# A change to a kernel

A Trainium2 kernel in raw Bass. Each change is traced through the code before it is run; then its result is given, and at the end why.

## The inputs

From the reference program:

~~~python
D_MODEL = 1024
BATCH = 1
SEQ = 256
DEPTH = 2
DEC_BATCH = 8
DEC_SEQ = 4
PAST_LEN = 1024
PAGE_SIZE = 128
HEAD_DIM = 64
LRU_WIDTH = D_MODEL // 2
LRU_BLOCKS = 8
LRU_BLOCK_W = LRU_WIDTH // LRU_BLOCKS
LRU_C = 8.0
CONV_W = 4
SWA_HEADS = (D_MODEL // 2) // HEAD_DIM
SWA_KV_HEADS = 2
SWA_GROUP = SWA_HEADS // SWA_KV_HEADS
SWA_WINDOW = 128
EVEN_MIX = LRU_WIDTH + SWA_HEADS * HEAD_DIM
DIL_WINDOWS = (128, 512, 2048)
DIL_RATES = (1, 4, 16)
N_DIL = 3
DIL_HEADS = 8
ODD_IN = N_DIL * 3 * DIL_HEADS * HEAD_DIM
ODD_MIX = DIL_HEADS * HEAD_DIM
BAND_BLOCK = 128
N_EXPERTS = 64
N_EXPERT_GROUPS = 8
TOPK_GROUPS = 4
TOP_K = 8
D_EXPERT = 256
D_SHARED = 256
ROUTED_SCALE = 2.5
MOE_BLOCK = 128
LN_EPS = 1e-5
DEEPNORM_ALPHA = (2 * DEPTH) ** 0.25
DEEPNORM_BETA = (8 * DEPTH) ** -0.25
N_EVEN = (DEPTH + 1) // 2
N_ODD = DEPTH // 2
kernel_name = 'hybrid_lru_swa_dilated_moe_step'
F32 = jnp.float32
~~~

The reference program's inputs, by name, type and shape:

~~~text
x_prompt: float32 [1, 256, 1024]
x_sample: float32 [8, 4, 1024]
state_lru_h: float32 [1, 8, 512]
state_lru_conv: float32 [1, 8, 3, 512]
cache_swa_kv: float32 [1, 8, 128, 2, 2, 64]
cache_dil1_kv: float32 [1, 8, 128, 2, 8, 64]
cache_dil2_kv: float32 [1, 8, 512, 2, 8, 64]
cache_dil3_kv: float32 [1, 8, 1024, 2, 8, 64]
w_in_even: float32 [1, 1024, 1792]
conv_w: float32 [1, 4, 512]
conv_b: float32 [1, 512]
w_rgate: float32 [1, 8, 64, 64]
b_rgate: float32 [1, 512]
w_igate: float32 [1, 8, 64, 64]
b_igate: float32 [1, 512]
lru_lambda: float32 [1, 512]
swa_sinks: float32 [1, 8]
w_out_even: float32 [1, 1024, 1024]
w_in_odd: float32 [1, 1024, 4608]
w_out_odd: float32 [1, 512, 1024]
ln1_g: float32 [2, 1024]
ln1_b: float32 [2, 1024]
ln2_g: float32 [2, 1024]
ln2_b: float32 [2, 1024]
w_router: float32 [2, 1024, 64]
router_bias: float32 [2, 64]
w_exp_gate: float32 [2, 64, 1024, 256]
w_exp_up: float32 [2, 64, 1024, 256]
w_exp_down: float32 [2, 64, 256, 1024]
w_sh_gate: float32 [2, 1024, 256]
w_sh_up: float32 [2, 1024, 256]
w_sh_down: float32 [2, 256, 1024]
~~~

## The kernel

This version passes the check below. Parts that the changes do not touch are left out, as marked.

~~~python
from contextlib import ExitStack
import numpy as np
import concourse.bass as bass
from concourse import mybir
# ... lines 5 to 10 stand in the diff
P = 128
D = 1024
NC = D // P
NPR, NSA = 256, 32
NT = NPR + NSA
NTP = 3 * P
NB, TS = 8, 4
ROWS = (P, P, NSA)
HD = 64
NH = 8
NE = 64
DE = 256
CAP = 64
WINDOWS = (0, 42, 86, 128)
REGION = 192
# ... lines 26 to 29 left out
BANK = 512
# ... lines 31 to 36 left out
LRU_TILES = 4
CONVW = 4
SEQ_S = CONVW - 1 + TS
XRW = CONVW - 1 + NPR + NB * SEQ_S
CW = XRW - (CONVW - 1)
# ... lines 42 to 84 left out
    before = (g8[None, :] < g8[:, None]).astype(np.float32).reshape(1, 64)
# ... lines 86 to 111 left out
        self.eng, self.sem, self.n = eng, sem, 0
# ... lines 113 to 118 left out
def build(nc, a, o):
    ctx = ExitStack()
    with ctx:
        def sb(name, shape, dt=F32):
            return ctx.enter_context(nc.sbuf_tensor(name, shape, dt))
        def sem(name):
            return ctx.enter_context(nc.semaphore(name))
        def per_layer(name):
            return [sem(f"{name}_{layer}") for layer in range(2)]
        ps = ctx.enter_context(nc.psum_tensor("ps", [P, 8, BANK], F32))
# ... lines 129 to 134 stand in the diff
        gb = sb("gb", [P, 2, D])
        stats = sb("stats", [P, 3, 8])
        ident, tri, ones = (square[:, i * P:(i + 1) * P] for i in range(3))
        turn_b = sb("turn_b", [P, 2, 3, P + 6], BF16)
        valid, invalid = misc[:, 0:3], misc[:, 3:6]
        thresholds = misc[:, 6:6 + PASSES]
        slots_narrow, slots_wide, starts = (misc[:, 6 + PASSES + 64 * k:6 + PASSES + 64 * k + 64] for k in range(3))
        row_slot = misc[:, MISC - NH - 66:MISC - NH - 65]
# ... lines 143 to 148 stand in the diff
            for name, shape in sizes:
                n = int(np.prod(shape))
                v = arena[:, at:at + n]
                if len(shape) == 2:
                    v = v.rearrange("p (a b) -> p a b", b=shape[1])
                elif len(shape) == 3:
                    v = v.rearrange("p (a b c) -> p a b c", b=shape[1], c=shape[2])
                views[name] = v
                at += n
            assert at <= 16900, at
            return views, at
        EV, _ = cut([("xr", (LRU_TILES, XRW)), ("xc", (LRU_TILES, CW)), ("rg", (LRU_TILES, CW)),
                     ("ig", (LRU_TILES, CW)), ("gel", (4, NT)), ("q", (4, NT)),
                     ("kv", (2, NT)), ("vtok", (3, P)), ("ktok", (3, P)), ("ktd", (NB, P)), ("qz", (NB, 32)),
                     ("s", (3, 256)), ("pt", (2, 256)), ("dist", (384,)), ("dd", (2, 160)), ("sd", (2, 160)),
                     ("ptd", (2, 2 * P)), ("osb", (512,)), ("st_in", (512,)), ("stc", (4, 36)), ("decay", (LRU_TILES, CW)),
                     ("wg", (8, P)), ("st", (4, 40)), ("sp", (8, 4)), ("sink", (25,)), ("sm", (8, 16))])
        EV["st_out"] = EV["st_in"]
        OD, _ = cut([("qk", (2, 3, 4 * NT)), ("v", (3, 3, 512)), ("work", (5380,))])
# ... lines 168 to 194 stand in the diff
        s_const = sem("s_const")
        s_ident = sem("s_ident")
        s_x_rest = sem("s_x_rest")
# ... lines 198 to 200 left out
        s_ring = [[sem(f"s_ring_{layer}_{s}") for s in range(RING)] for layer in range(2)]
        s_free = [[sem(f"s_free_{layer}_{s}") for s in range(RING)] for layer in range(2)]
        s_ring_dn = [[sem(f"s_ring_dn_{layer}_{q}") for q in range(2)] for layer in range(2)]
# ... lines 204 to 223 left out
        IDLE = {0: (7, (0, 0, 9)), 1: (7, (15, 0, 0)), 2: (7, (8, 13, 6))}
# ... lines 225 to 228 left out
        def keep_busy(pe, bank, n, tile=ident):
# ... lines 230 to 235 left out
        def xt_pe(pe, turn, between={}):
            for place, t in enumerate(norm_order(turn)):
                if turn == 0:
                    pe.wait_ge(*((s_x_rest, 32) if t else (s_x, 16)))
                else:
                    bank, counts = IDLE[turn - 1]
# ... lines 242 to 256 left out
        def xt_copy(eng, copy, turn, hf, blocks=range(3)):
# ... lines 258 to 261 left out
        ACC_SAMPLES, TOK_A, TOK_B, WORK = 4, 5, 6, 7
# ... lines 263 to 270 left out
        def ready(turn, t, hf=1):
# ... lines 272 to 280 left out
        def samples_act(act, turn):
            act.wait_ge(s_f, ready(turn, 2))
            for j in range(4):
                act.activation(f_samp[0:NSA, 256 * j:256 * j + 256], ps[32 * j:32 * j + 32, 4, 0:256],
                               ACT.Copy).then_inc(s_fsamp, 1)
        def first_part(act, L, t):
            rows = slice(0, ROWS[t])
# ... lines 288 to 294 stand in the diff
                act.wait_ge(s_ln, LN_ALL * turn + LN_S[turn][t])
                m = ROWS[t]
                act.activation(ln_scratch[0:m], x_tok[0:m, t, :], ACT.Square, bias=col(t, MINUS_MEAN),
                               accum_out=col(t, SQUARES)).then_inc(s_rt_ln, 1)
                act.wait_ge(s_rt_ln, LN_ALL_ACT * turn + 2 * LN_ORDER[turn].index(t) + 1)
                act.activation(col(t, ROOT), col(t, SQUARES), ACT.Sqrt, bias=col(t, EPS_COL),
                               scale=1 / D).then_inc(s_rt_ln, 1)
# ... lines 302 to 415 left out
        def ev_tile_pe(pe, k, chunks=range(NC)):
# ... lines 417 to 431 left out
            if NC - 1 in chunks:
                ins.then_inc(s_ep, 1)
                if k % 6 == 5 or k == 13:
                    pe.wait_ge(s_ep, k + 1)
                    pe.sem_inc(s_free[0][slot_of(m)], 1)
# ... lines 437 to 440 left out
        def ev_tile_act(act, k):
# ... lines 442 to 447 left out
            act.activation(dst, src, ACT.Copy).then_inc(s_ep_copied[0], 1)
        lru = {}
        def ev_prepare_dve(v):
# ... lines 451 to 456 left out
            for j in range(LRU_TILES):
                _, samp = ev_xr_dst(j)
# ... lines 459 to 461 left out
            v.sem_inc(s_xr, 1)
# ... lines 463 to 477 left out
            v.sem_inc(s_xr, 1)
        def ev_lru_dve(v):
            ch, st = lru["chain"], EV["st"]
            xr, xc = EV["xr"], EV["xc"]
            def conv(j):
# ... lines 483 to 486 left out
                v.tensor_copy(samp[:, :, CONVW - 1:SEQ_S],
                              ps[:, 4 + k % 2, NPR:NT].rearrange("p (b s) -> p b s", s=TS)).then_inc(s_ep_copied[1], 1)
# ... lines 489 to 494 left out
                v.sem_inc(s_conv, 1)
            def scan_input(j):
# ... lines 497 to 501 left out
                v.sem_inc(s_arg, 1)
            def scan(j):
# ... lines 504 to 506 left out
                first = slice(SAMP0 - 1, SAMP0 - 1 + SEQ_S * (NB - 1) + 1, SEQ_S)
# ... lines 508 to 510 left out
            def gated(j):
# ... lines 512 to 521 left out
                v.sem_inc(s_aout, 1)
            return conv, scan_input, scan, gated
        def ev_lru_end_dve(v, scan_input, scan, gated):
# ... lines 525 to 538 left out
            for j in range(LRU_TILES):
                _, samp = ev_xr_dst(j)
                ch(v.tensor_copy(stc[:, j, 12:36].rearrange("p (b s) -> p b s", s=3), samp[:, :, TS:SEQ_S]))
            v.sem_inc(s_aout, 1)
# ... lines 543 to 562 left out
        def ev_lru_end_act(act):
# ... lines 564 to 570 left out
            act.activation(EV["st_out"][0:36, :], ps[0:36, 7, :], ACT.Copy).then_inc(s_so_copied, 1)
# ... lines 572 to 595 left out
        def ev_kvt_act(act):
            for n, (dst, bank) in enumerate((("vtok", 6), ("ktok", 7))):
                act.wait_ge(s_kvt, n + 1)
                act.activation(EV[dst][:, 0:2, :], ps[:, bank, 0:2 * P].rearrange("p (t n) -> p t n", n=P), ACT.Copy)
                act.activation(EV[dst][0:NSA, 2, :], ps[0:NSA, bank, 2 * P:3 * P], ACT.Copy).then_inc(s_kvt_copied, 1)
# ... lines 601 to 613 left out
        class Prompt:
# ... lines 615 to 620 left out
            def scores(self, n, width):
# ... lines 622 to 624 left out
        def prompt_pe(pe, c, between={}):
            L = c.layer
            def scores(n):
# ... lines 628 to 682 left out
        def prompt_dve(v, c, between={}):
# ... lines 684 to 708 left out
            for n in range(2 * NH):
# ... lines 710 to 714 left out
                v.scalar_tensor_tensor(out=c.s[:, n % c.depth, 0:w], in0=c.dist[qb], scalar=slope8(h),
                                       in1=c.scores(n, w), op0=ALU.mult, op1=ALU.add).then_inc(s_sp, 1)
# ... lines 717 to 730 left out
        def prompt_act(act, c, between={}):
# ... lines 732 to 738 left out
            def copy(n):
# ... lines 740 to 743 left out
                act.activation(c.pt[:, n % 2, 0:w], ps[:, 3, 0:w], ACT.Copy).then_inc(s_ptc, 1)
# ... lines 745 to 749 left out
            def turned(qb):
                act.wait_ge(s_ot, 2 * L + qb + 1)
                tile0 = 4 if L == 0 else 0
                act.activation(mixT[:, tile0:tile0 + 4, qb * P:(qb + 1) * P],
                               ps[:, 7, :].rearrange("p (i t) -> p i t", i=4), ACT.Copy).then_inc(s_otc, 1)
# ... lines 755 to 770 left out
        def ev_dec_qz(eng_copy, v):
# ... lines 772 to 776 left out
            for s in range(2):
                rows = slice(HD * s, HD * s + HD)
                for i in range(4):
                    ch(v.tensor_copy(qz[rows, 4 * s + i], src[rows, i]))
            v.sem_inc(s_qz, 1)
# ... lines 782 to 785 left out
        def ev_dec_pe(pe):
# ... lines 787 to 794 left out
            def scores():
                pe.wait_ge(s_qz, 1)
                pe.wait_ge(s_kd_copied, 2)
                for g in range(2):
                    for bb in range(4):
                        b = 4 * g + bb
                        rows, at = slice(32 * bb, 32 * bb + 32), g * (P + NSA)
# ... lines 802 to 841 left out
        def ev_dec_dve(v, conv, scan_input):
# ... lines 843 to 853 left out
            def maxima():
                v.wait_ge(s_sd, 1)
                for g in range(2):
                    at = g * (P + NSA)
# ... lines 858 to 868 left out
            def outputs():
                v.wait_ge(s_od, 1)
                src = ps[:, 7, 0:256].rearrange("p (b h t) -> p b h t", h=NH, t=TS)
                for s in range(2):
                    rows = slice(HD * s, HD * s + HD)
                    for i in range(4):
                        dst = mixT[rows, 4 + i, NPR:NT].rearrange("p (b t) -> p b t", t=TS)
                        v.tensor_copy(dst, src[rows, :, 4 * s + i, :]).then_inc(s_mix[0], 1)
# ... lines 877 to 884 left out
        def ev_dec_act(act):
# ... lines 886 to 891 left out
            def turned():
                act.wait_ge(s_ptd, 1)
                for g in range(2):
                    act.activation(EV["ptd"][:, g, 0:P], ps[:, 7, 2 * g * P:(2 * g + 1) * P],
                                   ACT.Copy).then_inc(s_ptd_copied, 1)
                    act.activation(EV["ptd"][0:NSA, g, P:2 * P], ps[0:NSA, 7, (2 * g + 1) * P:(2 * g + 2) * P],
                                   ACT.Copy).then_inc(s_ptd_copied, 1)
# ... lines 899 to 920 left out
        def out_proj_pe(pe):
# ... lines 922 to 925 left out
            def samples(tiles):
                for j in tiles:
                    for d in range(4):
                        at = j * BANK + 256 * (d % 2)
# ... lines 930 to 940 left out
            for m in (3, 4):
                pe.sem_inc(s_free[0][slot_of(m)], 1)
# ... lines 943 to 945 left out
        s_rt = per_layer("s_rt")
        s_sel = sem("s_sel")
# ... lines 948 to 952 left out
        s_sh = sem("s_sh")
        s_sy = sem("s_sy")
# ... lines 955 to 961 stand in the diff
        s_xg = per_layer("s_xg")
        s_gu = per_layer("s_gu")
# ... lines 964 to 966 left out
        s_htc = per_layer("s_htc")
        s_dn = per_layer("s_dn")
# ... lines 969 to 976 stand in the diff
            pe.wait_ge(s_tp_copied[0], 3 * (2 * L + 2))
            pe.wait_ge(s_tp_copied[1], 3 * (2 * L + 2))
            pe.wait_ge(s_wr, 32 * (L + 1))
            for c in range(NC // 2):
                for s in range(2):
                    ins = pe.matmul(ps[NE * s:NE * s + NE, 3, 0:NT], MO["wr"][:, NC // 2 * s + c, :],
                                    xT[:, NC // 2 * s + c, 0:NT], start=c == 0, stop=c == NC // 2 - 1)
            ins.then_inc(s_lg, 1)
        def moe_logits_pe(pe, L):
            pe.wait_ge(s_sc, 2 * L + 1)
            pe.wait_ge(s_pad, 4 + 2 * L)
            for t in range(3):
                ins = pe.matmul(ps[:, 2, t * NE:(t + 1) * NE], MO["lgt"][:, t * P:(t + 1) * P], two_eyes, start=True,
# ... lines 990 to 996 stand in the diff
                ins = pe.matmul(ps[:, 3, 0:NE], ones, sel[:, u, :], start=u == 0, stop=u == 2)
            ins.then_inc(s_ps, 1)
            for t in range(3):
                for u in range(t + 1):
                    ins = pe.matmul(ps[:, 2, t * NE:(t + 1) * NE], tri if u == t else ones, sel[:, u, :],
# ... lines 1002 to 1020 left out
        def moe_shared_down_pe(pe, L):
# ... lines 1022 to 1041 left out
            pe.sem_inc(s_free[L][slot_of(SHARED[L])], 1)
        route_chain = {}
        def moe_route_dve(v, L):
            ch = route_chain[L] = Chain(v, s_rt[L])
            M = MO
            sc, bi, sel, gate = M["scores"], M["biased"], M["sel"], M["gate"]
            v.wait_ge(s_sc, 2 * L + 2)
            v.wait_ge(s_wr, 32 * (L + 1))
            ch(v.tensor_tensor(bi, sc, M["rb"].unsqueeze(1).broadcast_to([P, 3, NE]), ALU.add))
# ... lines 1051 to 1054 left out
            ch(v.tensor_tensor(M["gs"], M["top"][:, :, 0].rearrange("p (t g) -> p t g", t=3),
                               M["top"][:, :, 1].rearrange("p (t g) -> p t g", t=3), ALU.add))
            gt = M["gt"].rearrange("p t (g f) -> p t g f", g=8)
            eq = M["eq"].rearrange("p t (g f) -> p t g f", g=8)
# ... lines 1059 to 1065 left out
            ch(v.tensor_reduce(M["rank"], gt, AX.X, ALU.add))
# ... lines 1067 to 1071 left out
            ch(v.tensor_scalar(M["gs"], keep, BIG, -BIG, ALU.mult, ALU.add))
            ch(v.tensor_tensor(b4, b4, M["gs"].unsqueeze(3).broadcast_to([P, 3, 8, 8]), ALU.add))
# ... lines 1074 to 1076 left out
            ch(v.tensor_tensor(sel, M["rep"], bi, ALU.not_equal))
            ch(v.tensor_tensor(sel, sel, valid.unsqueeze(2).broadcast_to([P, 3, NE]), ALU.mult))
            v.sem_inc(s_sel, 1)
        def moe_gates_dve(v, L):
            M, ch = MO, route_chain[L]
            sc, sel, gate = M["scores"], M["sel"], M["gate"]
# ... lines 1083 to 1095 left out
            v.sem_inc(s_sel, 1)
        def moe_pos_dve(v, L):
            M, ch = MO, route_chain[L]
            sm, sel, pos = M["cnt"], M["sel"], M["pos"]
            counts, own, lead, ends = M["counts"], M["own"], M["lead"], M["ends"]
# ... lines 1101 to 1107 left out
            ch(v.tensor_scalar(sm[:, 7:8], sm[:, 6:7], float(CAP), None, ALU.is_le))
            ch(v.scalar_tensor_tensor(out=M["tab"], in0=slots_wide, scalar=sm[:, 7:8], in1=slots_narrow, op0=ALU.mult,
                                      op1=ALU.add))
            ch(v.scalar_tensor_tensor(out=M["lead_sel"], in0=lead.unsqueeze(1).broadcast_to([P, 3, NE]), scalar=sm[:, 7:8],
                                      in1=sel, op0=ALU.mult, op1=ALU.mult))
            v.wait_ge(s_ps, 2 * L + 2)
# ... lines 1114 to 1123 stand in the diff
            v.wait_ge(s_pm[L], 2)
            for t in range(3):
                for e in (0, 2):
                    ins = v.tensor_scalar(pm[:, t, WINDOWS[e]:WINDOWS[e] + CAP], M["tab"], M["pos"][:, t, e:e + 1], None,
                                          ALU.is_equal)
            ch(ins)
# ... lines 1130 to 1138 stand in the diff
            sm, counts, lead = M["cnt"], M["counts"], M["lead"]
            ch(v.tensor_scalar(lead, lead, sm[:, 7:8], None, ALU.mult))
            ch(v.tensor_reduce(sm[:, 0:1], counts[:, 1:1 + NE], AX.X, ALU.max))
# ... lines 1142 to 1147 left out
            v.sem_inc(s_disp, 1)
        def moe_rows_dve(v, L):
            M, ch = MO, route_chain[L]
            sm, counts, lead, ends = M["cnt"], M["counts"], M["lead"], M["ends"]
            ch(v.tensor_scalar(sm[:, 1:2], sm[:, 7:8], float(NT - NARROW), float(NARROW), ALU.mult, ALU.add))
            ch(v.scalar_tensor_tensor(out=ends, in0=counts[:, 1:1 + NE], scalar=sm[:, 1:2], in1=lead, op0=ALU.min, op1=ALU.add))
            for u in range(2):
                rows = slice(CAP * u, CAP * u + CAP)
                ch(v.tensor_scalar(M["rows"][rows], ends[rows, u:NE:2], row_slot[rows], None, ALU.is_gt))
                ch(v.scalar_tensor_tensor(out=M["rows"][rows], in0=lead[rows, u:NE:2], scalar=row_slot[rows],
                                          in1=M["rows"][rows], op0=ALU.is_le, op1=ALU.mult))
        def moe_shared_dve(v, L, j):
# ... lines 1160 to 1167 stand in the diff
            act.activation(col(0, OFFSET), col(0, EPS_COL), ACT.Sigmoid)
            act.wait_ge(s_lg, 2 * L + 1)
            act.activation(MO["lgt"][:, 0:NT], ps[:, 3, 0:NT], ACT.Copy).then_inc(s_sc, 1)
            first_part(act, L, 2)
# ... lines 1172 to 1208 stand in the diff
                    pool.tensor_copy(turn_b[:, q, :, P:P + 6].rearrange("p t (k u) -> p t k u", u=2),
                                     gparts[:, :, :, bass.ds((i % 16) * 4 + 2 * q, 2)]).then_inc(s_pm[L], 1)
            def slots_of(i):
                pool.wait_ge(s_pm[L], PM_STEPS * i + 1)
                pool.sem_inc(s_pm[L], 1)
                pool.tensor_copy(cur, MO["pos"][:, :, bass.ds((i % 16) * 4, 4)]).then_inc(s_pm[L], 1)
                pool.tensor_copy(MO["pad"][:, 0:1], misc[:, bass.ds(6 + i // 16, 1)]).then_inc(s_pm[L], 1)
                pool.wait_ge(s_pm[L], PM_STEPS * i + 4)
                pool.sem_inc(s_pm[L], 1)
                pool.tensor_scalar(slots, MO["tab"], MO["pad"][:, 0:1], None, ALU.add).then_inc(s_pm[L], 1)
                pool.wait_ge(s_pm[L], PM_STEPS * i + 6)
                pool.sem_inc(s_pm[L], 1)
                for k in range(2):
                    for t in range(3):
                        for e in range(k, 4, 2):
                            ins = pool.tensor_scalar(eo[:, k, t, WINDOWS[e]:WINDOWS[e] + CAP], slots, cur[:, t, e:e + 1], None,
                                                     ALU.is_equal)
                    ins.then_inc(s_pm[L], 1)
# ... lines 1227 to 1237 stand in the diff
            with pool.Fori(1, iterations(pool) + 1) as i:
# ... lines 1239 to 1253 stand in the diff
        def turn_pe(pe, L, n, q, it):
            pe.wait_ge(s_pm[L], PM_STEPS * it + PM_STEPS + 1)
            at = 0
            for t in range(3):
                m = ROWS[t]
# ... lines 1259 to 1265 stand in the diff
        def up_pe(pe, L, n, q, it):
            pe.wait_ge(s_pgtc[L], 2 * n + 2)
            for u in range(2):
                s = slot_of(EXP0[L] + 2 * q + u)
                pe.wait_ge(s_ring[L][s], static_dma[L][s] + (it + 1) * 32)
            for c in range(NC):
# ... lines 1272 to 1283 left out
        def down_pe(pe, L, n, q, it, last=False):
            pe.wait_ge(s_ring_dn[L][q], (it + 1) * 32)
            for hf in range(2):
# ... lines 1287 to 1290 left out
                for j in range(2):
                    for u in range(2):
                        w = ring[:, slot_of(EXP0[L] + 2 * q + u), 4096:6144].rearrange("p (j n) -> p j n", j=2)
                        ins = pe.matmul(ps[64 * u:64 * u + CAP, TOK_A + hf, :], MO["hT"][:, j, 64 * u:64 * u + CAP],
# ... lines 1295 to 1323 stand in the diff
            first(0, 0, 0)
            with eng.Fori(0, more) as i:
                step(2 * i + 1, 1, i)
                step(2 * i + 2, 0, i + 1)
            step(2 * more + 1, 1, more)
# ... lines 1329 to 1335 stand in the diff
                        turn_pe(pe, L, n, q, it)
                    if k >= 2:
                        pe.wait_ge(s_xg[L], 2 * n + k - 1)
# ... lines 1339 to 1363 left out
        def moe_pairs_act(act, L):
            act.wait_ge(s_disp, L + 1)
            def tokens(n, k):
                act.wait_ge(s_ga[L], 2 * n + k + 1)
                act.activation(MO["xg"][:, 2 * k:2 * k + 2, :],
                               ps[:, TOK_A + k % 2, 0:2 * REGION].rearrange("p (c s) -> p c s", c=2),
                               ACT.Copy).then_inc(s_xg[L], 1)
            def hidden(n):
                act.wait_ge(s_ht[L], n + 1)
                act.activation(MO["hT"], ps[:, WORK, 0:2 * P].rearrange("p (j s) -> p j s", j=2),
                               ACT.Copy).then_inc(s_htc[L], 1)
# ... lines 1375 to 1386 stand in the diff
            def first(n, q, it):
                for k in range(4):
# ... lines 1389 to 1401 left out
                    hidden(n)
            def last(n, q, it):
# ... lines 1404 to 1410 stand in the diff
            v.wait_ge(s_disp, L + 1)
            def turned(n, q):
                v.wait_ge(s_pgt[L], n + 1)
                filled = MO["rows"][:, bass.ds(n % (NE // 2), 1)]
                v.tensor_copy(pgt[:, q, 0:2 * P].rearrange("p (t m) -> p t m", t=2),
                              ps[:, turn_bank(q), 0:2 * (P + 6)].rearrange("p (t m) -> p t m", t=2)[:, :, 0:P])
                v.tensor_copy(pgt[:, q, 2 * P:NT], ps[:, turn_bank(q), 2 * (P + 6):2 * (P + 6) + NSA]).then_inc(s_pgtc[L], 1)
                v.tensor_scalar(MO["gsum"][:, 0:12].rearrange("p (t g) -> p t g", t=2),
                                ps[:, turn_bank(q), 0:2 * (P + 6)].rearrange("p (t m) -> p t m", t=2)[:, :, P:P + 6],
                                filled, None, ALU.mult)
                v.tensor_scalar(MO["gsum"][:, 12:18], ps[:, turn_bank(q), 2 * (P + 6) + NSA:2 * (P + 6) + NSA + 6],
                                filled, None, ALU.mult).then_inc(s_pgtc[L], 1)
                v.wait_ge(s_pgtc[L], 2 * n + 2)
                for u in range(2):
                    rows = slice(64 * u, 64 * u + 64)
                    v.tensor_reduce(MO["own_gate"][rows, q:q + 1],
                                    MO["gsum"].rearrange("p (k u) -> p u k", u=2)[rows, u, :], AX.X,
                                    ALU.add).then_inc(s_own[L], 1)
# ... lines 1429 to 1441 stand in the diff
                v.wait_ge(s_si[L], n + 1)
                v.scalar_tensor_tensor(out=MO["h"], in0=MO["sg"], scalar=MO["own_gate"][:, q:q + 1],
                                       in1=ps[:, WORK, DE:2 * DE], op0=ALU.mult, op1=ALU.mult).then_inc(s_h2[L], 1)
            def first(n, q, it):
                turned(n, q)
                hidden(n, q)
            def step(n, q, it):
                turned(n, q)
# ... lines 1450 to 1456 stand in the diff
        s_kst = [sem("s_kst_0"), sem("s_kst_1")]
        s_dp = sem("s_dp")
# ... lines 1459 to 1493 left out
        def chunk_of(b, ck):
            if ck == 4:
                return g1c[b % 4]
            at = ck * D if ck < 4 else 4 * D + (ck - 5) * D
# ... lines 1498 to 1527 left out
        def v_item_pe(pe, n, chunks=range(NC)):
            quarter, t = divmod(OD_ITEMS[n][1], 2)
            w = wait_slot(pe, 1, 1 + quarter // 2).rearrange("p (c n) -> p c n", c=NC)
# ... lines 1531 to 1541 left out
        def od_stage_pe(pe):
            scores, weights_t, values, turn = odd_prompt_pe(pe)
# ... lines 1544 to 1556 left out
            for n, (kind, a_, b_) in enumerate(OD_ITEMS):
# ... lines 1558 to 1562 left out
                if kind == "qk":
                    m = (0, 3, 4, 5)[a_]
                    w = wait_slot(pe, 1, m).rearrange("p (c n) -> p c n", c=NC)
# ... lines 1566 to 1587 left out
                for last, slots in ((("qk", 0, 5), (0,)), (("v", 8, 0), (1, 2)), (("qk", 1, 5), (3,)),
                                    (("qk", 2, 5), (4,)), (("qk", 3, 5), (5,))):
                    if (kind, a_, b_) == last:
                        pe.wait_ge(s_op, n + 1)
                        for m in slots:
                            pe.sem_inc(s_free[1][slot_of(m)], 1)
# ... lines 1594 to 1672 left out
        def odd_prompt_pe(pe):
            def scores(block):
# ... lines 1675 to 1680 left out
                for g in range(3):
                    for s in range(2):
                        rows = slice(HD * s, HD * s + HD)
# ... lines 1684 to 1712 left out
        def odd_prompt_dve(v):
            def statistics(n):
                _, qb, s = unit(n)
# ... lines 1716 to 1738 left out
        def odd_prompt_act(act):
# ... lines 1740 to 1744 left out
            def copy(n):
# ... lines 1746 to 1749 left out
                act.activation(p_pt[:, n % 2, 0:w], unit_scores(n), ACT.Copy).then_inc(s_ptc, 1)
            def turned(block):
                i, qb = divmod(block, 2)
                act.wait_ge(s_ot, 2 + block + 1)
                act.activation(mixT[:, i, qb * P:(qb + 1) * P], ps[:, 6 + block % 2, P:2 * P], ACT.Copy).then_inc(s_otc, 1)
            return exps, copy, turned
        def od_dec_prepare(pool):
# ... lines 1757 to 1762 left out
            for g in range(3):
                for i in range(4):
                    src = OD["q"][:, g, i, NPR:NT].rearrange("p (b t) -> p b t", t=TS)
                    for s in range(2):
                        rows = slice(HD * s, HD * s + HD)
                        pool.tensor_copy(q8[rows, g, i, 2 * i + s], src[rows]).then_inc(s_qz1, 1)
            pool.wait_ge(s_qz1, 25)
            pool.tensor_copy(kns, OD["k"][:, :, :, NPR:NT]).then_inc(s_qz1, 1)
# ... lines 1771 to 1791 left out
        def od_dec_pe(pe):
            turn = lambda g, ck: od_dec_turn(pe, g, ck)
            for g in range(2):
                def scores(ck):
# ... lines 1796 to 1833 left out
                pe.transpose(flat[0:3 * NSA, 7 * P:8 * P], s1[:, OLD:OLD + 3 * NSA], ident).then_inc(s_p1, 1)
# ... lines 1835 to 1844 left out
                pe.matmul(ps[:, 7, :], pt1[0:3 * NSA, 7, :], own_v, start=False, stop=True).then_inc(s_o1, 1)
                pe.wait_ge(s_o1, g + 1)
                for bb in range(4):
                    pe.sem_inc(s_free[1][slot_of(6 + 4 * g + bb)], 1)
# ... lines 1849 to 1856 left out
            pe.sem_inc(s_free[1][slot_of(14)], 1)
        def od_out_pe(pe, t, blocks):
            rows = ROWS[t]
# ... lines 1860 to 1886 left out
        def od_dec_dve(v):
            def outputs_copy(g):
                v.wait_ge(s_ot1, g + 1)
                for s in range(2):
                    rows = slice(HD * s, HD * s + HD)
# ... lines 1892 to 1894 left out
            for g in range(2):
# ... lines 1896 to 1919 left out
                own = row_head.unsqueeze(2).broadcast_to([P, NH, HD])
# ... lines 1921 to 1926 left out
        def od_dec_act(act):
            copy = lambda dst, src: act.activation(dst, src, ACT.Copy)
            for g in range(2):
# ... lines 1930 to 1940 left out
                act.activation(pt1[:, 0:4, :], flat[:, 0:4 * P].rearrange("p (k r) -> p k r", k=4),
                               ACT.Copy).then_inc(s_p1c, 1)
                act.wait_ge(s_p1, 2 * g + 2)
                act.activation(pt1[:, 4:7, :], flat[:, 4 * P:7 * P].rearrange("p (k r) -> p k r", k=3),
                               ACT.Copy).then_inc(s_p1c, 1)
                act.activation(pt1[0:3 * NSA, 7, :], flat[0:3 * NSA, 7 * P:8 * P], ACT.Copy).then_inc(s_p1c, 1)
# ... lines 1947 to 1957 left out
        def _(sp):
# ... lines 1959 to 1980 left out
            def expert(L, i, u, first=False):
# ... lines 1982 to 1984 left out
                gate, up, down = glu(s, *[x[e] if first else x[bass.ds(e, 1)].rearrange("a k n -> (a k) n") for x in w])
# ... lines 1986 to 2012 left out
            def gain_bias(turn, g, b):
# ... lines 2014 to 2017 left out
                sp.dma_start(gb[:, 0, :], g.rearrange("(a n) -> a n", a=1).broadcast_to([P, D])).then_inc(s_gb, 16)
                sp.dma_start(gb[:, 1, :], b.rearrange("(a n) -> a n", a=1).broadcast_to([P, D])).then_inc(s_gb, 16)
# ... lines 2020 to 2023 left out
            xp = a["x_prompt"][0].rearrange("(t p) n -> t p n", p=P)
# ... lines 2025 to 2036 left out
            for kind, w in enumerate((a["w_rgate"][0], a["w_igate"][0])):
                for s in range(2):
                    rows = slice(HD * s, HD * s + HD)
# ... lines 2040 to 2144 left out
        def _(pool):
# ... lines 2146 to 2189 left out
        def _(act):
# ... lines 2191 to 2214 left out
        def _(v):
# ... lines 2216 to 2254 left out
        def _(pe):
# ... lines 2256 to 2309 left out
    for name, shape in _OUTS:
# ... lines 2311 to 2315 left out
~~~

## The check

Each version is built for the chip and then run in the instruction-level simulator with its race detector on. The run must end, and the outputs must be finite and agree with the reference within bounds. A version can fail by a data race, a semaphore race, a deadlock, NaN or inf, wrong values, a read of memory that it has not written, or a refusal by the build. The simulator fills memory that was never written with NaN and refuses most reads of bytes that still belong to an earlier tile.

## Change 1, to the kernel above

~~~diff
--- before.py
+++ after.py
@@ -5,6 +5,7 @@
 F32 = mybir.dt.float32
 I32 = mybir.dt.int32
 BF16 = mybir.dt.bfloat16
+F32R = mybir.dt.float32r
 ALU = mybir.AluOpType
 ACT = mybir.ActivationFunctionType
 AX = mybir.AxisListType
@@ -129,6 +130,7 @@
         ring = sb("ring", [P, RING, SLOT])
         x_tok = sb("x_tok", [P, 3, D])
         xT = sb("xT", [P, NC, NTP])
+        mix_at = -(-nc.sbuf_base // 32) * 32
         mixT = sb("mixT", [P, 8, NT])
         square = sb("square", [P, 3 * P])
         misc = sb("misc", [P, MISC])
@@ -143,6 +145,7 @@
         before = misc[:, MISC - NH - 65:MISC - NH - 1]
         row_slope = misc[:, MISC - NH - 1:MISC - NH]
         row_head = misc[:, MISC - NH:MISC]
+        arena_at = -(-nc.sbuf_base // 32) * 32
         arena = sb("arena", [P, 16900])
         def cut(sizes, base=0):
             views, at = {}, base
@@ -168,27 +171,33 @@
         od_v = OD["v"].rearrange("p a g n -> p a (g n)")
         OD["q"] = OD["qk"][:, 0].rearrange("p g (i t) -> p g i t", t=NT)
         OD["k"] = OD["qk"][:, 1].rearrange("p g (i t) -> p g i t", t=NT)
-        MO, _ = cut([("x_rest2", (D,)), ("ln", (D,)), ("yb", (3, D // 2)), ("y_rest", (D,)),
-                     ("xb", (8, D // 2)), ("own_gate", (2,)), ("gsum", (18,)), ("h", (DE,)), ("hT", (2, P)),
-                     ("sg", (DE,)), ("pgt", (2, NT // 2)), ("pm", (3, REGION // 2)), ("cur", (3, 4)), ("slots", (CAP,)), ("pad", (20,)), ("grest", (3, NE)), ("gparts", (9, NE // 2)),
-                     ("wr", (NC, NE)), ("lgt", (NTP,)), ("rb", (NE,)), ("scores", (3, NE)), ("biased", (3, NE)), ("top", (24, 8)),
-                     ("gs", (3, 8)), ("gt", (3, 64)), ("eq", (3, 64)), ("rank", (3, 8)), ("t8", (3, 8)),
-                     ("rep", (3, NE)), ("sel", (3, NE)), ("gate", (3, NE)), ("pos", (3, NE)), ("cnt", (16,)), ("counts", (66,)),
-                     ("own", (NE,)), ("lead", (NE,)), ("ends", (NE,)), ("lead_sel", (3, NE)), ("rows", (NE // 2,)), ("tab", (CAP,)),
-                     ("eo", (2, 3, REGION // 2)), ("xg", (NC, REGION))])
-        MO["shg"], MO["sh"] = (MO["yb"].rearrange("p k n -> p (k n)")[:, k * 2 * NT:(k + 1) * 2 * NT].rearrange(
+        XP_AT, PM_AT, PGT_AT, WR_AT = 2 * D, 7 * D, 7 * D + 3 * REGION, 10496
+        MO, _ = cut([("ln", (D,)), ("y", (D,)), ("xp", (5, D)), ("pm", (3, REGION)), ("pgt", (2, NT)),
+                     ("eo", (2, 3, REGION // 2)), ("h", (DE,)), ("hT", (2, P)), ("sg", (DE,)), ("own_gate", (2,)),
+                     ("pmb", (3, REGION // 2)), ("gsum", (18,)), ("cur", (3, 4)), ("slots", (CAP,)), ("pad", (20,))])
+        late, _ = cut([("wr", (NC, NE)), ("lgt", (NTP,)), ("rb", (NE,)), ("scores", (3, NE)), ("biased", (3, NE)),
+                       ("top", (24, 8)), ("grest", (3, NE)), ("gparts", (9, NE // 2)),
+                       ("gs", (3, 8)), ("gt", (3, 64)), ("eq", (3, 64)), ("rank", (3, 8)), ("t8", (3, 8)),
+                       ("rep", (3, NE)), ("sel", (3, NE)), ("gate", (3, NE)), ("pos", (3, NE)), ("cnt", (16,)),
+                       ("counts", (66,)), ("own", (NE,)), ("lead", (NE,)), ("ends", (NE,)), ("lead_sel", (3, NE)),
+                       ("rows", (NE // 2,)), ("tab", (CAP,)), ("xg", (NC, REGION))], WR_AT)
+        MO.update(late)
+        def rounded(name, shape, at):
+            return nc.alloc_sbuf_tensor_at(name, [P] + shape, F32R, offset=at)
+        xp = rounded("xp", [5, D], arena_at + 4 * XP_AT)
+        pm = rounded("pm", [3, REGION], arena_at + 4 * PM_AT)
+        pgt = rounded("pgt", [2, NT], arena_at + 4 * PGT_AT)
+        yy = rounded("yy", [2, D], mix_at)
+        full = lambda ap: ap.bitcast(F32)
+        MO["shg"], MO["sh"] = (mixT[:, :, :].rearrange("p j t -> p (j t)")[:, k * 2 * NT:(k + 1) * 2 * NT].rearrange(
             "p (j t) -> p j t", j=2) for k in range(2))
         two_eyes = arena[:, 16900 - NE:16900]
         def logits_prepare(v):
             v.memset(MO["lgt"][:, NT:NTP], 0.0).then_inc(s_pad, 1)
             v.tensor_tensor(two_eyes, ident[:, 0:NE], ident[:, NE:2 * NE], ALU.add).then_inc(s_pad, 1)
         gparts = MO["gparts"].rearrange("p k n -> p (k n)").bitcast(BF16).rearrange("p (t k n) -> p t k n", t=3, k=3)
-        f_samp, ln_scratch = MO["y_rest"], MO["ln"]
-        xb = MO["xb"].rearrange("p k n -> p (k n)").bitcast(BF16).rearrange("p (k n) -> p k n", k=8)
-        x_rest = [mixT[:, :, :].rearrange("p j t -> p (j t)")[:, t * D:(t + 1) * D] for t in range(2)] + [MO["x_rest2"]]
-        yb = MO["yb"].rearrange("p k n -> p (k n)").bitcast(BF16).rearrange("p (k n) -> p k n", k=3)
-        pgt = MO["pgt"].rearrange("p q n -> p (q n)").bitcast(BF16).rearrange("p (q n) -> p q n", q=2)
-        pm = MO["pm"].rearrange("p t n -> p (t n)").bitcast(BF16).rearrange("p (t n) -> p t n", t=3)
+        pmb = MO["pmb"].rearrange("p t n -> p (t n)").bitcast(BF16).rearrange("p (t n) -> p t n", t=3)
+        f_samp, ln_scratch = MO["y"], MO["ln"]
         eo_flat = MO["eo"].rearrange("p k t n -> p (k t n)")
         eo = eo_flat.bitcast(BF16).rearrange("p (k t n) -> p k t n", k=2, t=3)
         n_iter = sb("n_iter", [P, 1], I32)
@@ -288,7 +297,7 @@
             if t == 0:
                 act.wait_ge(s_sout, (OUT0, OUT1)[L])
             wait_residual(act, 2 * L, t)
-            act.activation(xb[rows, part_at(t, 0)], x_tok[rows, t, :], ACT.Copy).then_inc(s_xb, 1)
+            act.activation(xp[rows, 2 * t, :], x_tok[rows, t, :], ACT.Copy).then_inc(s_xb, 1)
         def ln_act(act, turn):
             act.activation(col(0, ROOT), col(0, EPS_COL), ACT.Sqrt)
             def root(t):
@@ -955,7 +964,7 @@
         s_xb = sem("s_xb")
         s_rest = sem("s_rest")
         s_pm = per_layer("s_pm")
-        PM_STEPS, PM_DONE, FIRST = 12, 10, 0
+        PM_STEPS, PM_DONE, FIRST = 13, 10, 0
         s_ga = per_layer("s_ga")
         s_pgt = per_layer("s_pgt")
         s_pgtc = per_layer("s_pgtc")
@@ -969,8 +978,7 @@
         s_yb = per_layer("s_yb")
         s_yc = per_layer("s_yc")
         s_own = per_layer("s_own")
-        s_plast = sem("s_plast")
-        pgt_last = MO["wr"].rearrange("p c e -> p (c e)")[:, 0:NT]
+        s_xz = sem("s_xz")
         def iterations(eng):
             return eng.value_load(n_iter[0:1, 0:1], min_val=NE // 4 - 1, max_val=PASSES * NE // 4 - 1)
         def moe_route_pe(pe, L):
@@ -990,7 +998,7 @@
                                 stop=True)
             ins.then_inc(s_lg, 1)
         def moe_pos_pe(pe, L):
-            pe.wait_ge(s_sel, 3 * L + 1)
+            pe.wait_ge(s_sel, 4 * L + 1)
             pe.wait_ge(s_const, 36)
             sel = MO["sel"]
             for u in range(3):
@@ -1114,10 +1122,7 @@
             ch(v.scalar_tensor_tensor(out=pos, in0=ps[:, 2, 0:3 * NE].rearrange("p (t e) -> p t e", t=3), scalar=1.0,
                                       in1=sel, op0=ALU.add, op1=ALU.mult))
             ch(v.scalar_tensor_tensor(out=pos, in0=pos, scalar=-1.0, in1=M["lead_sel"], op0=ALU.add, op1=ALU.add))
-            for part in range(1, 3):
-                v.tensor_copy(pos[NSA * part:NSA * (part + 1), 2, :], pos[0:NSA, 2, :]).then_inc(s_rt[L], 1)
-                ch.n += 1
-            v.wait_ge(s_rt[L], ch.n)
+            ch(v.tensor_copy(pos[NSA:2 * NSA, 2, :], pos[0:NSA, 2, :]))
             v.sem_inc(s_pos, 1)
         def moe_first_slots_dve(v, L):
             M, ch = MO, route_chain[L]
@@ -1130,9 +1135,11 @@
             for t in range(3):
                 for e in (1, 3):
                     at = pm[:, t, WINDOWS[e]:WINDOWS[e] + CAP]
-                    ins = v.scalar_tensor_tensor(out=at, in0=M["tab"], scalar=M["pos"][:, t, e:e + 1], in1=at,
+                    ins = v.scalar_tensor_tensor(out=at, in0=M["tab"], scalar=M["pos"][:, t, e:e + 1], in1=full(at),
                                                  op0=ALU.is_equal, op1=ALU.add)
             ch(ins)
+            v.sem_inc(s_sel, 1)
+            ch(v.tensor_copy(pmb, full(pm[:, :, :])))
             v.sem_inc(s_sel, 1)
         def moe_passes_dve(v, L):
             M, ch = MO, route_chain[L]
@@ -1160,8 +1167,6 @@
                 v.wait_ge(s_sact, 2 * L + j + 1)
                 v.wait_ge(s_sgu, 4 * L + 2 * j + 2)
                 v.tensor_tensor(MO["sh"][:, j, :], MO["shg"][:, j, :], ps[:, 6 + j, 0:NT], ALU.mult).then_inc(s_sh, 1)
-        def part_at(t, part):
-            return 3 * t + part if t < 2 else 6 + part
         def moe_act_head(act, L):
             for t in range(L ^ 1, 2):
                 first_part(act, L, t)
@@ -1172,37 +1177,23 @@
             act.wait_ge(s_lg, 2 * L + 2)
             act.activation(MO["scores"], ps[:, 2, 0:3 * NE].rearrange("p (t e) -> p t e", t=3),
                            ACT.Sigmoid).then_inc(s_sc, 1)
-            for t in range(3):
-                rows = slice(0, ROWS[t])
-                act.wait_ge(s_rest, 6 * L + t + 1)
-                act.activation(xb[rows, part_at(t, 1)], x_rest[t][rows], ACT.Copy).then_inc(s_xb, 1)
-            act.activation(xb[NSA:2 * NSA, 6], x_rest[2][0:NSA], ACT.Copy).then_inc(s_xb, 1)
             for j in range(2):
                 act.wait_ge(s_sgu, 4 * L + 2 * j + 1)
                 act.activation(MO["shg"][:, j, :], ps[:, 4 + j, 0:NT], ACT.Silu).then_inc(s_sact, 1)
-            for t in range(3):
-                act.wait_ge(s_rest, 6 * L + 3 + t + 1)
-                out, rows = (xb[:, 3 * t + 2], P) if t < 2 else (xb[2 * NSA:3 * NSA, 6], NSA)
-                act.activation(out, x_rest[t][0:rows], ACT.Copy).then_inc(s_xb, 1)
         def moe_rest_dve(v, L):
             for t in range(3):
-                rows = slice(0, ROWS[t])
-                v.wait_ge(s_xb, 10 * L + t + 1)
-                v.tensor_tensor(x_rest[t][rows], x_tok[rows, t, :], xb[rows, part_at(t, 0)],
-                                ALU.subtract).then_inc(s_rest, 1)
-        def moe_rest_pool(pool, L):
-            pool.wait_ge(s_rest, 6 * L + 3)
-            for t in range(3):
-                rows = slice(0, ROWS[t])
-                pool.wait_ge(s_xb, 10 * L + (4, 5, 7)[t])
-                pool.tensor_tensor(x_rest[t][rows], x_rest[t][rows], xb[rows, part_at(t, 1)],
-                                   ALU.subtract).then_inc(s_rest, 1)
+                m = ROWS[t]
+                lo = xp[0:P, 2 * t + 1, :] if t < 2 else xp[NSA:2 * NSA, 4, :]
+                v.wait_ge(s_xb, 3 * L + t + 1)
+                v.tensor_tensor(lo, x_tok[0:m, t, :], full(xp[0:m, 2 * t, :]), ALU.subtract).then_inc(s_rest, 1)
         def moe_pairs_pool(pool, L):
             cur, slots = MO["cur"], MO["slots"]
-            moe_rest_pool(pool, L)
-            pool.wait_ge(s_sel, 3 * L + 1)
+            pool.wait_ge(s_sel, 4 * L + 1)
             pool.memset(eo_flat, 0.0).then_inc(s_pm[L], 1)
-            pool.memset(MO["pm"].rearrange("p t n -> p (t n)"), 0.0).then_inc(s_pm[L], 1)
+            pool.memset(full(pm[:, :, :]).rearrange("p t n -> p (t n)"), 0.0).then_inc(s_pm[L], 1)
+            pool.wait_ge(s_pm[L], 2)
+            pool.memset(full(xp[2 * NSA:P, 4, :]), 0.0).then_inc(s_xz, 1)
+            pool.wait_ge(s_xz, L + 1)
             pool.wait_ge(s_pos, L + 1)
             def gates_of(i):
                 for q in range(2):
@@ -1227,11 +1218,12 @@
                 pool.wait_ge(s_pm[L], PM_STEPS * i + 9)
                 pool.wait_ge(s_ga[L], 4 * i)
                 pool.wait_ge(s_pgt[L], 2 * i)
-                pool.tensor_tensor(pm, eo[:, 0], eo[:, 1], ALU.add).then_inc(s_pm[L], 1)
-                pool.wait_ge(s_pm[L], PM_STEPS * i + 10)
+                pool.tensor_tensor(pm[:, :, :], eo[:, 0], eo[:, 1], ALU.add).then_inc(s_pm[L], 1)
+                pool.tensor_tensor(pmb, eo[:, 0], eo[:, 1], ALU.add).then_inc(s_pm[L], 1)
+                pool.wait_ge(s_pm[L], PM_STEPS * i + 11)
                 pool.sem_inc(s_pm[L], 1)
                 gates_of(i)
-            pool.wait_ge(s_sel, 3 * L + 3)
+            pool.wait_ge(s_sel, 4 * L + 4)
             pool.sem_inc(s_pm[L], PM_STEPS - 3)
             gates_of(0)
             pool.wait_ge(s_disp, L + 1)
@@ -1239,15 +1231,14 @@
                 slots_of(i)
         def gather_pe(pe, L, n, k, it):
             if it is FIRST:
-                pe.wait_ge(s_sel, 3 * L + 2)
+                pe.wait_ge(s_sel, 4 * L + 2)
             else:
                 pe.wait_ge(s_pm[L], PM_STEPS * it + PM_DONE)
             for c in range(2 * k, 2 * k + 2):
-                for tile in range(7):
-                    m = 3 * NSA if tile == 6 else P
+                for tile in range(5):
                     ins = pe.matmul(ps[:, TOK_A + k % 2, (c % 2) * REGION:(c % 2 + 1) * REGION],
-                                    xb[0:m, tile, c * P:(c + 1) * P], pm[0:m, tile // 3, :],
-                                    start=tile == 0, stop=tile == 6)
+                                    xp[:, tile, c * P:(c + 1) * P], pm[:, tile // 2, :],
+                                    start=tile == 0, stop=tile == 4)
             ins.then_inc(s_ga[L], 1)
         def turn_bank(q):
             return TOK_B if q else WORK
@@ -1259,7 +1250,7 @@
                 w = m + 6
                 for u in range(2):
                     first = WINDOWS[2 * q + u]
-                    ins = pe.matmul(ps[CAP * u:CAP * u + CAP, turn_bank(q), at:at + w], pm[0:m, t, first:first + CAP],
+                    ins = pe.matmul(ps[CAP * u:CAP * u + CAP, turn_bank(q), at:at + w], pmb[0:m, t, first:first + CAP],
                                     turn_b[0:m, q, t, P - m:P + 6], start=True, stop=True)
                 at += w
             ins.then_inc(s_pgt[L], 1)
@@ -1295,29 +1286,28 @@
                                         w[:, j, hf * BANK:(hf + 1) * BANK], start=j == 0, stop=j == 1)
                 ins.then_inc(s_dn[L], 1)
         def scatter_pe(pe, L, n, q, between=None):
-            pe.wait_ge(s_yc[L], 4 * n + 4)
-            for part in range(3):
-                for d in range(4):
-                    pe.matmul(ps[32 * d:32 * d + 32, ACC_SAMPLES, 0:256], pgt[:, q, 2 * P:NT],
-                              yb[:, part, 256 * d:256 * d + 256], start=False, stop=False)
+            pe.wait_ge(s_yb[L], 4 * n + 2)
+            for d in range(4):
+                pe.matmul(ps[32 * d:32 * d + 32, ACC_SAMPLES, 0:256], full(pgt[:, q, 2 * P:NT]),
+                          MO["y"][:, 256 * d:256 * d + 256], start=False, stop=False)
+            pe.wait_ge(s_yc[L], 2 * n + 2)
             for t in range(2):
                 if t and between:
                     between()
-                for part in range(3):
+                for part in range(2):
                     for hf in range(2):
                         pe.matmul(ps[:, 2 * t + hf, :], pgt[:, q, t * P:(t + 1) * P],
-                                  yb[:, part, hf * BANK:(hf + 1) * BANK], start=False, stop=False)
+                                  yy[:, part, hf * BANK:(hf + 1) * BANK], start=False, stop=False)
         def scatter_last_pe(pe, L, n, q):
-            pe.wait_ge(s_plast, L + 1)
             for t in range(2):
                 for hf in range(2):
                     pe.wait_ge(s_yb[L], 4 * n + hf + 1)
-                    ins = pe.matmul(ps[:, 2 * t + hf, :], pgt_last[:, t * P:(t + 1) * P],
-                                    MO["y_rest"][:, hf * BANK:(hf + 1) * BANK], start=False, stop=True)
+                    ins = pe.matmul(ps[:, 2 * t + hf, :], full(pgt[:, q, t * P:(t + 1) * P]),
+                                    MO["y"][:, hf * BANK:(hf + 1) * BANK], start=False, stop=True)
                 ins.then_inc(s_f, 1)
             for d in range(4):
-                ins = pe.matmul(ps[32 * d:32 * d + 32, ACC_SAMPLES, 0:256], pgt_last[:, 2 * P:NT],
-                                MO["y_rest"][:, 256 * d:256 * d + 256], start=False, stop=True)
+                ins = pe.matmul(ps[32 * d:32 * d + 32, ACC_SAMPLES, 0:256], full(pgt[:, q, 2 * P:NT]),
+                                MO["y"][:, 256 * d:256 * d + 256], start=False, stop=True)
             ins.then_inc(s_f, 1)
         def over_pairs(eng, L, first, step, last):
             more = iterations(eng)
@@ -1329,7 +1319,9 @@
             last(2 * more + 1, 1, more)
             return more
         def moe_pairs_pe(pe, L):
-            pe.wait_ge(s_xb, 10 * (L + 1))
+            pe.wait_ge(s_xb, 3 * (L + 1))
+            pe.wait_ge(s_rest, 3 * (L + 1))
+            pe.wait_ge(s_xz, L + 1)
             def first(n, q, it):
                 for k in range(4):
                     if k == 2:
@@ -1375,12 +1367,12 @@
             def parts(n):
                 for hf in range(2):
                     act.wait_ge(s_dn[L], 2 * n + hf + 1)
-                    act.activation(yb[:, 0, hf * BANK:(hf + 1) * BANK], ps[:, TOK_A + hf, :],
+                    act.activation(MO["y"][:, hf * BANK:(hf + 1) * BANK], ps[:, TOK_A + hf, :],
                                    ACT.Copy).then_inc(s_yb[L], 1)
                 for hf in range(2):
-                    act.wait_ge(s_yc[L], 4 * n + hf + 1)
                     half = slice(hf * BANK, (hf + 1) * BANK)
-                    act.activation(yb[:, 1, half], MO["y_rest"][:, half], ACT.Copy).then_inc(s_yb[L], 1)
+                    act.wait_ge(s_yb[L], 4 * n + hf + 1)
+                    act.activation(yy[:, 0, half], MO["y"][:, half], ACT.Copy).then_inc(s_yb[L], 1)
             def silu(n):
                 act.wait_ge(s_gu[L], n + 1)
                 act.activation(MO["sg"], ps[:, WORK, 0:DE], ACT.Silu).then_inc(s_si[L], 1)
@@ -1404,7 +1396,7 @@
                 hidden(n)
                 for hf in range(2):
                     act.wait_ge(s_dn[L], 2 * n + hf + 1)
-                    act.activation(MO["y_rest"][:, hf * BANK:(hf + 1) * BANK], ps[:, TOK_A + hf, :],
+                    act.activation(MO["y"][:, hf * BANK:(hf + 1) * BANK], ps[:, TOK_A + hf, :],
                                    ACT.Copy).then_inc(s_yb[L], 1)
             over_pairs(act, L, first, step, last)
         def moe_pairs_dve(v, L):
@@ -1429,13 +1421,8 @@
             def outputs(n):
                 for hf in range(2):
                     half = slice(hf * BANK, (hf + 1) * BANK)
-                    v.wait_ge(s_yb[L], 4 * n + hf + 1)
-                    v.tensor_tensor(MO["y_rest"][:, half], ps[:, TOK_A + hf, :], yb[:, 0, half],
-                                    ALU.subtract).then_inc(s_yc[L], 1)
-                for hf in range(2):
-                    half = slice(hf * BANK, (hf + 1) * BANK)
                     v.wait_ge(s_yb[L], 4 * n + hf + 3)
-                    v.tensor_tensor(yb[:, 2, half], MO["y_rest"][:, half], yb[:, 1, half],
+                    v.tensor_tensor(yy[:, 1, half], MO["y"][:, half], full(yy[:, 0, half]),
                                     ALU.subtract).then_inc(s_yc[L], 1)
             def hidden(n, q):
                 v.wait_ge(s_own[L], 2 * n + 2)
@@ -1450,7 +1437,7 @@
                 outputs(n - 1)
                 hidden(n, q)
             def last(n, q, it):
-                v.tensor_copy(pgt_last, pgt[:, q, :]).then_inc(s_plast, 1)
+                pass
             over_pairs(v, L, first, step, last)
         s_op = sem("s_op")
         s_op_copied = [sem("s_op_copied_act"), sem("s_op_copied_dve")]
~~~

### Trace

1. The hunks in order.
- F32R is named. `mix_at` and `arena_at` record the base before `mixT` and `arena`.
- The MO layout is recut. `xp`, `pm`, `pgt` are F32R tensors at arena offsets and `yy` is one at `mix_at`. `shg`/`sh` move into mixT, and `pmb`, `y` appear.
- `first_part` writes xp. PM_STEPS goes 12 to 13, `s_plast` is dropped, `s_xz` is added, and s_sel goes from 3 to 4 per layer.
- `pos` gets one copy instead of two. DVE fills pm, then pmb.
- The rest parts move to DVE alone. Pool adds a tail memset and a second add. Gather has 5 tiles and turn reads pmb.
- Scatter uses `yy` with two parts, and samples use fp32 `y`. `scatter_last_pe` reads `pgt`. s_yc goes 4 to 2 per n, and DVE `last` becomes empty.

2. Do the aliases land on their cuts? In floats: ln 0, y 1024, xp 2048 to 7168, pm to 7744, pgt to 8320, eo to 8896, h 9152, hT 9408, sg 9664, own_gate 9666, pmb 9954, gsum 9972, cur 9984, slots 10048, pad 10068. XP_AT=2048, PM_AT=7168 and PGT_AT=7744 match, and 10068 lies below WR_AT=10496. Late: wr 11008, lgt 11392, rb 11456, scores 11648, biased 11840, top 12032, grest 12224, gparts 12512, gs through t8 12968, rep/sel/gate/pos 13736, cnt 13752, counts 13818, own/lead/ends 14010, lead_sel 14202, rows 14234, tab 14298, xg 15834. This stays under `two_eyes` at 16836. `yy` takes 2048 of mixT's 2304.

3. What do the moved cuts overlap? The OD cut puts q at 0 to 3456, k to 6912 and v to 11520. The old wr (10644 to 11156) lay over the last two v pieces of the sample rows. New wr and rb lie over the same two pieces, 10496 to 11520. The load's wait is left out. In EV, old and new wr both touch `s` and `pt`, and rb touches `dist` either way.

4. Can `xp` overwrite state still being sent out? `act.wait_ge(s_sout, (OUT0, OUT1)[L])` stands before tile 0 on ACT. Tiles 1 and 2 follow on ACT. DVE's low parts wait on s_xb. Pool's tail memset waits s_sel 4L+1, which follows DVE's `v.wait_ge(s_sc, 2 * L + 2)`, itself raised by ACT after first_part. The chain covers the writers. `ln_scratch` and `f_samp` now sit in the q region, and the printed waits on s_ln and s_f hold them behind the projection.

5. Who writes every byte of tile 4? ACT writes rows 0:32 and DVE rows 32:64, through `xp[NSA:2 * NSA, 4, :]`. Pool writes rows 64:128. Starts 0, 32 and 64 are quadrant starts, and the subtraction's two SBUF inputs both start at partition 0. PE waits s_xb 3(L+1), s_rest 3(L+1) and s_xz L+1, with three, three and one increments per layer. NaN from tile 4 is excluded.

6. Does pm match that tile? Rows 64:128 of tile 2 have sel=0 through `valid`. So pos = (x+1)*0, then -1+0 = -1, and no slot equals it. Rows 32:64 get the copied positions, which select the low part. The sum is hi+lo, as intended. Windows 0-64 and 86-150 are written, then 42-106 and 128-192 are added, which fills 192 columns.

7. s_sel: route gives 1, pm gives 2, pmb gives 3, gates gives 4. Gather waits 4L+2, after `ch(ins)`. Pool waits 4L+4, so pmb is finished before gates_of(0). For L=1 the values are 5 to 8. All printed waits agree.

8. s_pm: the memsets give 2, `sem_inc(PM_STEPS - 3)` gives 12, and gates give 14. turn_pe at it=0 waits 13+1=14. Loop i=1 waits 14. Then come 15, copies 16 and 17 (wait 17), 18, slots 19 (wait 19), 20, eo 21 and 22 (wait 22), pm 23, pmb 24 (wait 24), 25, gates 27. turn_pe at it=1 waits 27, and gather at it=1 waits 13+10=23. Trip 2 starts at its wait of 27. Trip i ends at 13i+14 on any trip, the last included.

9. Could the pmb add supply 23 before the pm add is done? The Trainium skill's GPSIMD page says a Q7 core starts N+1 only after its share of N, and an instruction completes when all eight cores have. So pm's increment comes first. Each core works on its own partitions of eo.

10. May Pool overwrite pm or pmb while they are in use? `pool.wait_ge(s_ga[L], 4 * i)` covers earlier gathers and `pool.wait_ge(s_pgt[L], 2 * i)` covers the turns reading pmb. At i=1 DVE's copy out of pm ended before s_sel 4L+3. Closed.

11. Output path, n=0: ACT copies TOK_A and TOK_B into y (s_yb 1, 2). It waits for each and rounds to yy[:,0] (3, 4). DVE waits 3 and 4, subtracts into yy[:,1], and s_yc becomes 2. PE waits s_yb 2 for the samples and s_yc 2 for `yy`. At n=5 these are s_yb 22 for samples, 23 and 24 for DVE, and s_yc 12. The last n gets only two s_yb, and `scatter_last_pe` waits 4n+1 and 4n+2. Balanced.

12. Could ACT overwrite y or yy under the previous scatter? It waits on s_dn of the new n. The step's order on PE is left out. Sample reads of y come before `between()`, no later than the last read of yy, which replaces yb under the same s_dn guard. The removed DVE read of TOK_A/TOK_B removes an access. ACT's read is covered by the s_yb and s_yc waits in scatter. Whether lines such as 1287 to 1290 wait on s_yc is not shown, and no guess is made.

13. mixT aliases: shg/sh occupy 0 to 1152. ACT fills shg after s_sgu, whose PE matmuls follow the output projection's reads. yy writes follow s_dn. The shared down projection shared storage with yb before, under the same order; its exact place is left out.

14. The dropped `pgt_last`: no later turned() overwrites pgt[:, q] within the layer, since DVE's `last` does nothing. up_pe waited s_pgtc 2n+2, so the bytes are written. Closed by `pe.wait_ge(s_pgtc[L], 2 * n + 2)`.

15. Operand rules: gather pairs F32R with F32R. Scatter pairs F32R `pgt` with F32R `yy`, M=128 and N=512, one bank. Sample column tiles use fp32 on both sides, and turn uses bf16 on both. Pool touches SBUF only. Would a build check object that rows 64:128 of xp are written through `full(...)` as fp32? The Trainium skill does not say. Zero needs no rounding. Values: hi+lo keeps about what three bf16 parts kept, and one-hot operands are exact.

16. Weighing: no printed line yields a fault. The riskiest new access is gather's full 128-row read of xp tile 4, closed by `pe.wait_ge(s_xz, L + 1)`. What remains is a builder rule on F32R producers and the left-out users of s_yc and the moved cuts. The forecast is that the version passes.

Verdict before the run: it passes the check (chance of passing: 75 in 100).

### Result

The version passed the check. It also gave the right result on a Trainium2 chip.

## Why change 1 passed

A near version failed with a data race:

~~~text
PsumBankConflict: PSUM bank conflict (core 0): Activation READ(ps) and the earlier DVE READ(ps) both use PSUM bank 5, partitions 0-31, and nothing orders them: the earlier instruction is DVE instruction #338 and engine Activation is only synchronized with DVE instructions through #335.
Prior Instruction I-2441 : DVE TensorTensor wait:S[s_yb_0]>=R[DVE_tmp_2438] out=[dt.float32r@yy_52_set+1024:[[2048, 128], [1, 512]]] in=[dt.float32@ps_set+2560:[[4096, 128], [1, 512]], dt.float32@yy_52_set:[[2048, 128], [1, 512]]] op=AluOpType.subtract  update:S[s_yc_0]++1
[cut]
~~~

From that version to this one:

~~~diff
--- before.py
+++ after.py
@@ -1287,5 +1287,5 @@
                 ins.then_inc(s_dn[L], 1)
         def scatter_pe(pe, L, n, q, between=None):
-            pe.wait_ge(s_yb[L], 4 * n + 4)
+            pe.wait_ge(s_yb[L], 4 * n + 2)
             for d in range(4):
                 pe.matmul(ps[32 * d:32 * d + 32, ACC_SAMPLES, 0:256], full(pgt[:, q, 2 * P:NT]),
@@ -1368,9 +1368,10 @@
                 for hf in range(2):
                     act.wait_ge(s_dn[L], 2 * n + hf + 1)
-                    act.activation(yy[:, 0, hf * BANK:(hf + 1) * BANK], ps[:, TOK_A + hf, :],
+                    act.activation(MO["y"][:, hf * BANK:(hf + 1) * BANK], ps[:, TOK_A + hf, :],
                                    ACT.Copy).then_inc(s_yb[L], 1)
                 for hf in range(2):
-                    act.activation(MO["y"][:, hf * BANK:(hf + 1) * BANK], ps[:, TOK_A + hf, :],
-                                   ACT.Copy).then_inc(s_yb[L], 1)
+                    half = slice(hf * BANK, (hf + 1) * BANK)
+                    act.wait_ge(s_yb[L], 4 * n + hf + 1)
+                    act.activation(yy[:, 0, half], MO["y"][:, half], ACT.Copy).then_inc(s_yb[L], 1)
             def silu(n):
                 act.wait_ge(s_gu[L], n + 1)
@@ -1421,6 +1422,6 @@
                 for hf in range(2):
                     half = slice(hf * BANK, (hf + 1) * BANK)
-                    v.wait_ge(s_yb[L], 4 * n + hf + 1)
-                    v.tensor_tensor(yy[:, 1, half], ps[:, TOK_A + hf, :], full(yy[:, 0, half]),
+                    v.wait_ge(s_yb[L], 4 * n + hf + 3)
+                    v.tensor_tensor(yy[:, 1, half], MO["y"][:, half], full(yy[:, 0, half]),
                                     ALU.subtract).then_inc(s_yc[L], 1)
             def hidden(n, q):
~~~

The output handoff could most easily have broken, because a down-projection result in `TOK_A` (bank 5) was wanted by two engines.

In the near version ACT copied both halves into `yy[:, 0]`. It then read the same banks again into `MO["y"]`, with no wait on DVE. DVE meanwhile subtracted straight from `ps[:, TOK_A + hf, :]` once `s_yb` allowed it. The message names that pair: DVE #338 reads `ps_set+2560`, and 2560 = 5 * 512 is bank 5. It writes `yy` at +1024, which is the first half of part 1. Activation's read of the same bank has no order after it. That fits ACT's second read of half 0 (likely, since no Activation instruction is printed).

Here only ACT reads the bank, once. `act.wait_ge(s_yb[L], 4 * n + hf + 1)` precedes the rounding copy from SBUF, and `v.wait_ge(s_yb[L], 4 * n + hf + 3)` precedes a subtraction whose operands, `MO["y"]` and `yy`, are both in SBUF.

The deciding rule comes from the message: two engines' reads of one bank and quadrant need an order. The Trainium skill's PSUM page agrees, listing ScalarE read with VectorE read as a collision that gives error 1004 and mostly wrong data. The near version on a chip: not run.

The trace in hindsight. Step 11 decided it, with the chain of `s_yb` 1, 2 for `y`, 3, 4 for `yy[:,0]`, then `s_yc` 2; n=5 recounts to 22, 23, 24 and 12. Step 12 noted that dropping the DVE read "removes an access", but did not say that two reads of one bank conflict, and step 16 put the main risk at `s_xz` instead. The layout sums and the `s_pm` trips (14, 23, 24, 27) also recount. 

The result settles step 15's doubt: the build accepts these fp32 memsets through `full(...)` into bytes read as F32R, and the values stay within the bounds. Steps 3, 12 and 13 rested on left-out lines for the `wr` load's wait, PE's step order and the shared projection's place.

To carry over. When a split into high and low parts is rewritten, list every engine that reads the source PSUM bank; two reads by different engines need an order, or one engine should copy to SBUF for the rest.
